# Producing the Winograd right-hand sums of w_out in DRAM during the GLA heads, and the queue that stores them

A Trainium2 kernel in Tile, reviewed for correctness before it was run.

## The reference

~~~python
import jax, jax.numpy as jnp
from jax import lax
import numpy as np
D_MODEL = 1024
BATCH = 1
SEQ = 1024
DEPTH = 1
D_MIX = 2 * D_MODEL
D_A = D_MIX // 2
D_B = D_MIX - D_A
A_GROUPS = 8
A_GROUP_DIM = D_A // A_GROUPS
A_CHUNK = 128
B_HEADS = 4
B_DK = D_B // 2 // B_HEADS
B_DV = D_B // B_HEADS
B_GATE_RANK = 16
B_GATE_TAU = 16.0
B_CHUNK = 64
D_IN = 3 * D_A + 2 * B_HEADS * B_DK + 2 * D_B + B_GATE_RANK
EPS = 1e-6
kernel_name = "hybrid_gmlp_gla_parallel_heads"
def rmsnorm(x, g):
    xf = x.astype(jnp.float32)
    y = xf * lax.rsqrt(jnp.mean(xf * xf, axis=-1, keepdims=True) + EPS)
    return (y * g.astype(jnp.float32)).astype(x.dtype)
def layernorm(x, g, b):
    xf = x.astype(jnp.float32)
    mu = jnp.mean(xf, axis=-1, keepdims=True)
    xc = xf - mu
    y = xc * lax.rsqrt(jnp.mean(xc * xc, axis=-1, keepdims=True) + EPS)
    return (y * g.astype(jnp.float32) + b.astype(jnp.float32)).astype(x.dtype)
def chunked_sgu(u, v, ln_g, ln_b, w_s, b_s):
    bsz, s = u.shape[:2]
    n = s // A_CHUNK
    vn = layernorm(v, ln_g, ln_b).reshape(bsz, n, A_CHUNK, A_GROUPS, A_GROUP_DIM)
    causal = jnp.tril(jnp.ones((A_CHUNK, A_CHUNK), dtype=bool))
    w = jnp.where(causal[None], w_s, jnp.zeros_like(w_s))
    sp = jnp.einsum('gts,bnsgc->bntgc', w, vn) + b_s.T[None, None, :, :, None]
    return u * sp.reshape(bsz, s, D_A).astype(u.dtype)
def gla_chunked(q, k, v, log_a):
    bsz, s = q.shape[:2]
    n = s // B_CHUNK
    f32 = jnp.float32
    def blk(t, d):
        return t.astype(f32).reshape(bsz, n, B_CHUNK, B_HEADS, d).transpose(0, 3, 1, 2, 4)
    q = blk(q, B_DK) * (B_DK ** -0.5)
    k = blk(k, B_DK)
    v = blk(v, B_DV)
    b = jnp.cumsum(blk(log_a, B_DK), axis=3)
    b_last = b[:, :, :, -1:, :]
    b_ref = b[:, :, :, B_CHUNK // 2 - 1:B_CHUNK // 2, :]
    qe = q * jnp.exp(b - b_ref)
    ke = k * jnp.exp(b_ref - b)
    scores = jnp.einsum('bhncd,bhnsd->bhncs', qe, ke)
    causal = jnp.tril(jnp.ones((B_CHUNK, B_CHUNK), dtype=bool))
    scores = jnp.where(causal, scores, 0.0)
    o_intra = jnp.einsum('bhncs,bhnsv->bhncv', scores, v)
    chunk_kv = jnp.einsum('bhncd,bhncv->bhndv', k * jnp.exp(b_last - b), v)
    decay = jnp.exp(b_last[:, :, :, 0, :])
    def step(state, inp):
        dec, kv = inp
        return dec[..., None] * state + kv, state
    s0 = jnp.zeros((bsz, B_HEADS, B_DK, B_DV), f32)
    _, s_prev = lax.scan(step, s0, (decay.transpose(2, 0, 1, 3), chunk_kv.transpose(2, 0, 1, 3, 4)))
    s_prev = s_prev.transpose(1, 2, 0, 3, 4)
    o_inter = jnp.einsum('bhncd,bhndv->bhncv', q * jnp.exp(b), s_prev)
    o = o_intra + o_inter
    return o.transpose(0, 2, 3, 1, 4).reshape(bsz, s, B_HEADS, B_DV)
def hybrid_layer(x, pre_g, w_in, w_a2, b_a2, a_ln_g, a_ln_b, a_w_s, a_b_s, b_norm_g, w_out, post_g):
    bsz, s, _ = x.shape
    h = rmsnorm(x, pre_g)
    z = jnp.einsum('bsd,de->bse', h, w_in)
    sizes = [D_A, D_A, D_A, B_HEADS * B_DK, B_HEADS * B_DK, D_B, D_B, B_GATE_RANK]
    cuts = np.cumsum(sizes)[:-1].tolist()
    a_u, a_v, a_gate, b_q, b_k, b_v, b_gate, b_lr = jnp.split(z, cuts, axis=-1)
    a_out = chunked_sgu(jax.nn.gelu(a_u, approximate=False), jax.nn.gelu(a_v, approximate=False),
                        a_ln_g, a_ln_b, a_w_s, a_b_s)
    a_out = a_out * jax.nn.silu(a_gate)
    gate_logit = jnp.einsum('bsr,re->bse', b_lr.astype(jnp.float32), w_a2.astype(jnp.float32)) + b_a2.astype(jnp.float32)
    log_a = jax.nn.log_sigmoid(gate_logit) / B_GATE_TAU
    o = gla_chunked(b_q.reshape(bsz, s, B_HEADS, B_DK), b_k.reshape(bsz, s, B_HEADS, B_DK),
                    b_v.reshape(bsz, s, B_HEADS, B_DV), log_a.reshape(bsz, s, B_HEADS, B_DK))
    o = rmsnorm(o, b_norm_g.reshape(B_HEADS, B_DV)).reshape(bsz, s, D_B).astype(x.dtype)
    b_out = o * jax.nn.silu(b_gate)
    mixed = jnp.concatenate([a_out, b_out], axis=-1)
    y = jnp.einsum('bse,ed->bsd', mixed, w_out)
    return x + rmsnorm(y, post_g)
def setup_inputs(seed: int = 0) -> dict:
    key = jax.random.key(seed)
    ks = jax.random.split(key, 13)
    f32 = jnp.float32
    nrm = lambda k, shp, sc: jax.random.normal(k, shp, f32) * sc
    return {
        "x": jax.random.normal(ks[0], (BATCH, SEQ, D_MODEL), f32),
        "pre_norm_g": 1.0 + nrm(ks[1], (DEPTH, D_MODEL), 0.02),
        "w_in": nrm(ks[2], (DEPTH, D_MODEL, D_IN), D_MODEL ** -0.5),
        "w_a2": nrm(ks[3], (DEPTH, B_GATE_RANK, B_HEADS * B_DK), B_GATE_RANK ** -0.5),
        "b_a2": nrm(ks[4], (DEPTH, B_HEADS * B_DK), 0.1),
        "a_ln_g": 1.0 + nrm(ks[5], (DEPTH, D_A), 0.02),
        "a_ln_b": nrm(ks[6], (DEPTH, D_A), 0.02),
        "a_w_s": nrm(ks[7], (DEPTH, A_GROUPS, A_CHUNK, A_CHUNK), A_CHUNK ** -0.5),
        "a_b_s": 1.0 + nrm(ks[8], (DEPTH, A_GROUPS, A_CHUNK), 0.02),
        "b_norm_g": 1.0 + nrm(ks[9], (DEPTH, D_B), 0.02),
        "w_out": nrm(ks[10], (DEPTH, D_MIX, D_MODEL), D_MIX ** -0.5),
        "post_norm_g": 1.0 + nrm(ks[11], (DEPTH, D_MODEL), 0.02),
    }
def reference(x, pre_norm_g, w_in, w_a2, b_a2, a_ln_g, a_ln_b, a_w_s, a_b_s, b_norm_g, w_out, post_norm_g):
    for l in range(DEPTH):
        x = hybrid_layer(x, pre_norm_g[l], w_in[l], w_a2[l], b_a2[l], a_ln_g[l], a_ln_b[l],
                         a_w_s[l], a_b_s[l], b_norm_g[l], w_out[l], post_norm_g[l])
    return x
_first_inputs = setup_inputs
def setup_inputs(seed=0):
    import zlib
    import numpy as np
    out = dict(_first_inputs(seed))
    spreads = {}
    factors = {}
    for name, (base, spread) in spreads.items():
        noise = np.random.default_rng([zlib.crc32(name.encode()), seed]).standard_normal(out[name].shape)
        drawn = base * np.exp(spread * noise) if base else spread * noise
        out[name] = __import__('jax').numpy.asarray(drawn.astype(out[name].dtype))
    for name, factor in factors.items():
        out[name] = (out[name] * factor).astype(out[name].dtype)
    return out
_narrow_inputs = setup_inputs
def setup_inputs(seed=0):
    out = dict(_narrow_inputs(seed))
    wider = {'a_ln_g': 12.0, 'a_ln_b': 12.0, 'a_b_s': 9.49, 'b_norm_g': 5.78, 'post_norm_g': 4.5}
    for name, times in wider.items():
        mean = out[name].mean()
        out[name] = (mean + times * (out[name] - mean)).astype(out[name].dtype)
    return out
_drawn_inputs = setup_inputs
def setup_inputs(seed=0):
    import zlib
    import numpy as np
    out = dict(_drawn_inputs(seed))
    spreads = {}
    factors = {}
    for name, (base, spread) in spreads.items():
        noise = np.random.default_rng([zlib.crc32(name.encode()), seed]).standard_normal(out[name].shape)
        drawn = base * np.exp(spread * noise) if base else spread * noise
        out[name] = __import__('jax').numpy.asarray(drawn.astype(out[name].dtype))
    for name, factor in factors.items():
        out[name] = (out[name] * factor).astype(out[name].dtype)
    return out
~~~

## The kernel before

This version produced NaN or inf:

~~~text
NonfiniteError: wo_d_483 has 262144 nan elements, 100%
~~~

~~~python
from contextlib import ExitStack
import concourse.bass as bass
import concourse.tile as tile
from concourse import mybir
from concourse.masks import make_identity
from concourse._compat import with_exitstack
F32 = mybir.dt.float32
F32R = mybir.dt.float32r
U8 = mybir.dt.uint8
AF = mybir.ActivationFunctionType
ALU = mybir.AluOpType
PSUM = bass.MemoryType.PSUM
P = 128
S = 1024
D = 1024
NT = S // P
KT = D // P
H = 4
DK = 128
DV = 256
G = 8
CH = 64
TAU = 16.0
EPS = 1e-6
C_U, C_V, C_G = 0, 1024, 2048
C_Q, C_K, C_BV, C_BG, C_LR = 3072, 3584, 4096, 5120, 6144
RANK = 16
@with_exitstack
def hybrid_layer(
    ctx: ExitStack,
    tc: tile.TileContext,
    x: bass.AP,
    pre_g: bass.AP,
    w_in: bass.AP,
    w_a2: bass.AP,
    b_a2: bass.AP,
    ln_g: bass.AP,
    ln_b: bass.AP,
    w_s: bass.AP,
    b_s: bass.AP,
    bn_g: bass.AP,
    w_out: bass.AP,
    post_g: bass.AP,
    out: bass.AP,
):
    nc = tc.nc
    x, out = x[0], out[0]
    pre_g, w_in, w_a2, b_a2 = pre_g[0], w_in[0], w_a2[0], b_a2[0]
    ln_g, ln_b, w_s, b_s = ln_g[0], ln_b[0], w_s[0], b_s[0]
    bn_g, w_out, post_g = bn_g[0], w_out[0], post_g[0]
    def row_bc(v, n):
        return v.rearrange("(o n) -> o n", o=1).to_broadcast([P, n])
    const = ctx.enter_context(tc.tile_pool(name="const", bufs=1))
    wts = ctx.enter_context(tc.tile_pool(name="wts", bufs=1))
    dram = ctx.enter_context(tc.tile_pool(name="dram", bufs=1, space=bass.MemoryType.DRAM))
    hps = ctx.enter_context(ExitStack())
    hp = hps.enter_context(tc.tile_pool(name="hp", bufs=1, side="right", reuse_waits="tile"))
    mixs = ctx.enter_context(ExitStack())
    mixp = mixs.enter_context(tc.tile_pool(name="mixp", bufs=1))
    psum = ctx.enter_context(tc.tile_pool(name="psum", bufs=8, space=PSUM))
    def bank():
        return psum.tile([P, 512], F32, tag="ps", name="ps")
    pending = []
    def later(fn, n=1):
        pending.append([n, fn])
    def tick():
        due = []
        for p in list(pending):
            p[0] -= 1
            if p[0] <= 0:
                pending.remove(p)
                due.append(p[1])
        for fn in due:
            fn()
    ident = const.tile([P, P], F32, name="ident")
    make_identity(nc, ident)
    LINE = 32
    neghalf = const.tile([P, LINE], F32, name="neghalf")
    nc.vector.memset(neghalf, -0.5)
    def rsqrt(dst, mean, more=None):
        if more is None:
            nc.gpsimd.tensor_scalar(out=dst, in0=mean, scalar1=EPS, scalar2=None, op0=ALU.add)
        else:
            nc.gpsimd.tensor_scalar(
                out=dst, in0=mean, scalar1=EPS, scalar2=more, op0=ALU.add, op1=ALU.add
            )
        nc.gpsimd.tensor_tensor(out=dst, in0=dst, in1=neghalf[:, : dst.shape[-1]], op=ALU.pow)
    def split(hi, lo, src, eng=None):
        nc.scalar.copy(out=hi, in_=src)
        (eng or nc.vector).tensor_tensor(out=lo, in0=src, in1=hi.bitcast(F32), op=ALU.subtract)
    def mm3(ps, a, b, start, stop, goes_on=False):
        how = {"skip_group_check": True} if goes_on else {}
        nc.tensor.matmul(ps, a[0], b[0], start=start, stop=False, **how)
        nc.tensor.matmul(ps, a[0], b[1], start=False, stop=False, **how)
        nc.tensor.matmul(ps, a[1], b[0], start=False, stop=stop, **how)
    W = 512
    def granule(shape):
        g = wts.tile([P, 2] + shape, F32R, tag="gr", name="gr", bufs=4)
        return g[:, 0], g[:, 1]
    def raw_tile(shape):
        return wts.tile([P] + shape, F32, tag="raw", name="raw", bufs=3)
    def block_a(cols, before=lambda k2: None, fine=False, early=0):
        got = []
        for k2 in range(KT // 2):
            before(k2)
            raw = raw_tile([2, W])
            c = 0
            for c0, n in cols:
                (nc.scalar if k2 < early else nc.sync).dma_start(
                    raw[:, :, c : c + n],
                    w_in[k2 * 256 : (k2 + 1) * 256, c0 : c0 + n].rearrange("(k p) c -> p k c", p=P),
                )
                c += n
            hi, lo = granule([2, W])
            if fine:
                for j in range(2):
                    split(hi[:, j], lo[:, j], raw[:, j])
            else:
                split(hi, lo, raw)
            got += [(hi[:, j], lo[:, j]) for j in range(2)]
        return got
    def block_b(cols):
        got = []
        for k4 in range(KT // 4):
            raw = raw_tile([4, 256])
            for i, c0 in enumerate(cols):
                nc.sync.dma_start(
                    raw[:, :, i * P : (i + 1) * P],
                    w_in[k4 * 512 : (k4 + 1) * 512, c0 : c0 + P].rearrange("(k p) c -> p k c", p=P),
                )
            hi, lo = granule([4, 256])
            split(hi, lo, raw)
            got += [(hi[:, j], lo[:, j]) for j in range(4)]
        return got
    hTh, hTl = (
        [hp.tile([P, 4, S], F32R, tag="q", name="hT", bufs=4) for _ in range(2)] for _ in range(2)
    )
    hp.tile([P, 56], F32, name="pad")
    def hT(k, cols):
        return hTh[k // 4][:, k % 4, cols], hTl[k // 4][:, k % 4, cols]
    def proj_tok(ts, blk):
        ps = [bank() for _ in ts]
        for k, w in enumerate(blk):
            for p, t in zip(ps, ts):
                mm3(p, hT(k, slice(t * P, (t + 1) * P)), w, k == 0, k == KT - 1)
            if k % 4 == 3:
                tick()
        return ps
    def proj_col(hf, blk, i):
        ps = bank()
        for k, (wh, wl) in enumerate(blk):
            c = slice(i * P, (i + 1) * P)
            mm3(ps, (wh[:, c], wl[:, c]), hT(k, slice(hf * 512, (hf + 1) * 512)), k == 0, k == KT - 1)
            if k % 4 == 3:
                tick()
        return ps
    def slot_b(shape, dt=F32):
        return mixp.tile(shape, dt, tag="mixB", name="mixB", bufs=3)
    v0, sg0 = slot_b([P, NT, DV]), slot_b([P, NT, DV])
    lr_raw = const.tile([P, KT, RANK], F32, name="lr_raw")
    def evac_gate(sg, src, bg):
        nc.scalar.activation(out=sg, in_=src, func=AF.Silu)
        nc.gpsimd.tensor_tensor(out=sg, in0=sg, in1=bg, op=ALU.mult)
    def first_block(ts):
        for t, p in zip(ts, proj_tok(ts, blk)):
            nc.scalar.copy(out=v0[:, t], in_=p[:, 0:DV])
            evac_gate(sg0[:, t], p[:, DV:], bg0)
    with tc.tile_pool(name="pre", bufs=2) as pre:
        xts = {}
        def load(t, n=1):
            xts[t] = pre.tile([P, D], F32, tag="xt", name="xt", bufs=3)
            for i in range(n):
                c = slice(i * D // n, (i + 1) * D // n)
                nc.sync.dma_start(xts[t][:, c], x[t * P : (t + 1) * P, c])
        def prep(t):
            xt = xts.pop(t)
            h = pre.tile([P, D], F32, tag="h", name="h", bufs=2)
            ss = pre.tile([P, LINE], F32, tag="ss", name="ss", bufs=3)
            halves = [slice(j * W, (j + 1) * W) for j in range(2)]
            if t == 0:
                for j, c in enumerate(halves):
                    nc.scalar.activation(
                        out=h[:, c], in_=xt[:, c], func=AF.Square, scale=D ** -0.5, accum_out=ss[:, j : j + 1]
                    )
            else:
                nc.scalar.activation(out=h, in_=xt, func=AF.Square, scale=D ** -0.5, accum_out=ss[:, 0:1])
            rstd = ss[:, 0:1]
            rsqrt(rstd, rstd, ss[:, 1:2] if t == 0 else None)
            for j, c in enumerate(halves):
                nc.vector.scalar_tensor_tensor(
                    out=h[:, c], in0=xt[:, c], scalar=rstd, in1=gain[:, c], op0=ALU.mult, op1=ALU.mult
                )
                pt = bank()
                for k in range(4):
                    kk = 4 * j + k
                    nc.tensor.transpose(pt[:, k * P : (k + 1) * P], h[:, kk * P : (kk + 1) * P], ident)
                ts = slice(t * P, (t + 1) * P)
                split(hTh[j][:, :, ts], hTl[j][:, :, ts], pt.rearrange("p (k c) -> p k c", k=4))
        load(0, 2)
        gain = pre.tile([P, D], F32, name="gain", bufs=1)
        nc.sync.dma_start(gain, row_bc(pre_g, D))
        prep(0)
        blk = block_a(
            ((C_BV, DV), (C_BG, DV)), lambda k2: load(1) if k2 == 2 else None, fine=True, early=2
        )
        load(2)
        bg0 = const.tile([P, DV], F32, tag="bg", name="bg0")
        nc.gpsimd.dma_start(bg0, row_bc(bn_g[0:DV], DV))
        nc.sync.dma_start(
            lr_raw, w_in[:, C_LR : C_LR + RANK].rearrange("(k p) c -> p k c", p=P)
        )
        for t in range(NT - 2):
            first_block((t,))
            if t + 3 < NT:
                load(t + 3)
            if t == 0:
                prep(1)
            prep(t + 2)
    mix_d = dram.tile([2 * H, P, S], F32, name="mix_d")
    wo_d = dram.tile([8, 4, P, 2 * W], F32, name="wo_d")
    def wout_sums(j, half):
        b = mixp.tile([P, 4, 256], F32, tag="wb", name="wb")
        hi = mixp.tile([P, 4, 256], F32R, tag="wh", name="wh")
        for i, (row, col) in enumerate(((8, 0), (8, 1), (0, 0), (0, 1))):
            c = col * W + half * 256
            nc.sync.dma_start(b[:, i], w_out[(row + j) * P : (row + j + 1) * P, c : c + 256])
        def sums():
            sub = lambda out, a, c: nc.vector.tensor_tensor(out=out, in0=a, in1=c, op=ALU.subtract)
            sub(b[:, 0], b[:, 1], b[:, 0])
            sub(b[:, 1], b[:, 3], b[:, 1])
            sub(b[:, 3], b[:, 3], b[:, 0])
            sub(b[:, 2], b[:, 2], b[:, 3])
            split(hi, b.bitcast(F32R), b)
            for part, c in ((hi.bitcast(F32), half * 256), (b, W + half * 256)):
                nc.gpsimd.dma_start(wo_d[j, :, :, c : c + 256].rearrange("i p c -> p i c"), part)
        return sums
    with tc.tile_pool(name="gla", bufs=1) as gp:
        causal = gp.tile([P, P], F32, tag="ks", name="causal")
        nc.gpsimd.memset(causal, 1.0)
        nc.gpsimd.affine_select(
            out=causal, in_=causal, pattern=[[1, P]], base=0, channel_multiplier=-1,
            compare_op=ALU.is_ge, fill=0.0,
        )
        causal_m = gp.tile([P, 4, P], U8, name="causal_m")
        for j in range(4):
            nc.vector.tensor_copy(causal_m[:, j], causal)
        seg = gp.tile([P, 512], F32, name="seg")
        nc.vector.memset(seg, 1.0)
        nc.vector.memset(seg.rearrange("p (n c) -> p n c", c=CH)[:, :, 0:1], 0.0)
        w2_raw = gp.tile([P, 512], F32, tag="ks", name="w2_raw")
        nc.gpsimd.memset(w2_raw, 0.0)
        for i in range(4):
            nc.gpsimd.dma_start(w2_raw[32 * i : 32 * i + RANK], w_a2)
        w2 = gp.tile([P, H * DK], F32R, name="w2")
        nc.scalar.copy(out=w2, in_=w2_raw)
        nc.vector.tensor_tensor(
            out=w2[32:64], in0=w2_raw[32:64], in1=w2[32:64].bitcast(F32), op=ALU.subtract
        )
        ba = gp.tile([P, LINE], F32, name="ba")[:, 0:H]
        nc.gpsimd.dma_start(ba, b_a2.rearrange("(h p) -> p h", p=P))
        scm = gp.tile([P, 4, P], F32, name="scm")
        nc.gpsimd.memset(scm, 0.0)
        w_lr = [gp.tile([P, 4, P], F32R, tag="sc" + i, name="w_lr", bufs=2) for i in "hl"]
        for r, w in enumerate(w_lr):
            nc.gpsimd.memset(w.bitcast(F32), 0.0)
            src = lr_raw[:, 4 * r : 4 * r + 4]
            for i in (0, 1, 3):
                nc.scalar.copy(out=w[:, :, 32 * i : 32 * i + RANK], in_=src)
            nc.gpsimd.tensor_tensor(
                out=w[:, :, 64 : 64 + RANK], in0=src, in1=w[:, :, 0:RANK].bitcast(F32), op=ALU.subtract
            )
        lrT = gp.tile([P, S], F32R, name="lrT")
        for hf in range(2):
            first_block((NT - 2 + hf,))
            pl = bank()
            c = slice(hf * 512, (hf + 1) * 512)
            for k in range(KT):
                for i, part in enumerate(hT(k, c)):
                    nc.tensor.matmul(
                        pl, w_lr[k // 4][:, k % 4], part,
                        start=(k == 0 and i == 0), stop=(k == KT - 1 and i == 1),
                    )
            nc.scalar.copy(out=lrT[:, c], in_=pl)
            nc.vector.tensor_tensor(
                out=lrT[96:128, c], in0=pl[96:128], in1=lrT[96:128, c].bitcast(F32), op=ALU.subtract
            )
        tt = nc.vector.tensor_tensor
        stt = nc.vector.scalar_tensor_tensor
        sc_q = DK ** -0.5
        def gates(hd, hf):
            pz = bank()
            nc.tensor.matmul(
                pz, w2[:, hd * DK : (hd + 1) * DK], lrT[:, hf * 512 : (hf + 1) * 512],
                start=True, stop=True,
            )
            bias = ba[:, hd : hd + 1]
            f = gp.tile([P, 8, CH], F32, tag="f", name="f")
            sp = f.rearrange("p n c -> p (n c)")
            nc.scalar.activation(out=sp, in_=pz, func=AF.Abs, bias=bias)
            m = gp.tile([P, 8, CH], F32, tag="m", name="m")
            mf = m.rearrange("p n c -> p (n c)")
            nc.vector.tensor_scalar(
                out=mf, in0=pz, scalar1=bias, scalar2=0.0, op0=ALU.add, op1=ALU.min
            )
            nc.scalar.activation(out=sp, in_=sp, func=AF.Exp, scale=-1.0)
            nc.scalar.activation(out=sp, in_=sp, func=AF.Ln, bias=1.0)
            tt(out=mf, in0=mf, in1=sp, op=ALU.subtract)
            b = gp.tile([P, 8, CH], F32, tag="b", name="b")
            nc.vector.tensor_tensor_scan(
                out=b.rearrange("p n c -> p (n c)"), data0=seg, data1=mf, initial=0.0,
                op0=ALU.mult, op1=ALU.add,
            )
            d = gp.tile([P, 8, CH], F32, tag="d", name="d")
            tt(
                out=d, in0=b, in1=b[:, :, CH // 2 - 1 : CH // 2].to_broadcast([P, 8, CH]),
                op=ALU.subtract,
            )
            nc.gpsimd.tensor_tensor(
                out=f, in0=b[:, :, CH - 1 : CH].to_broadcast([P, 8, CH]), in1=b, op=ALU.subtract
            )
            ke = gp.tile([P, 8, CH], F32, tag="ke", name="ke")
            nc.scalar.activation(out=ke, in_=d, func=AF.Exp, scale=-1.0 / TAU)
            nc.scalar.activation(out=d, in_=d, func=AF.Exp, scale=1.0 / TAU)
            nc.scalar.activation(out=b, in_=b, func=AF.Exp, scale=1.0 / TAU)
            nc.scalar.activation(out=f, in_=f, func=AF.Exp, scale=1.0 / TAU)
            dec = gp.tile([P, LINE, 1], F32, tag="dec", name="dec", bufs=2)[:, 0:8]
            nc.vector.tensor_copy(dec, b[:, :, CH - 1 : CH])
            dec2 = gp.tile([P, LINE, 1], F32, tag="dec2", name="dec2", bufs=3)[:, 0:4]
            tt(out=dec2, in0=dec[:, 0::2], in1=dec[:, 1::2], op=ALU.mult)
            return b, d, f, ke, dec, dec2, m
        def parts(tag, shape, bufs):
            return [gp.tile(shape, F32R, tag=tag + i, name=tag + i, bufs=bufs) for i in "hl"]
        def qk(hd, got):
            blk = block_b((C_Q + hd * DK, C_K + hd * DK))
            for hf in range(2):
                b, d, f, ke, dec, dec2, m = gates(hd, hf)
                pk = proj_col(hf, blk, 1).rearrange("p (n c) -> p n c", c=CH)
                ks = gp.tile([P, 8, CH], F32, tag="ks", name="ks")
                tt(out=ke, in0=pk, in1=ke, op=ALU.mult)
                tt(out=ks[:, 1::2], in0=pk[:, 1::2], in1=f[:, 1::2], op=ALU.mult)
                tt(out=f[:, 0::2], in0=pk[:, 0::2], in1=f[:, 0::2], op=ALU.mult)
                tt(out=ks[:, 0::2], in0=f[:, 0::2], in1=dec[:, 1::2].to_broadcast([P, 4, CH]), op=ALU.mult)
                qs = m
                pq = proj_col(hf, blk, 0).rearrange("p (n c) -> p n c", c=CH)
                stt(out=d, in0=pq, scalar=sc_q, in1=d, op0=ALU.mult, op1=ALU.mult)
                stt(out=qs[:, 0::2], in0=pq[:, 0::2], scalar=sc_q, in1=b[:, 0::2], op0=ALU.mult, op1=ALU.mult)
                stt(out=b[:, 1::2], in0=pq[:, 1::2], scalar=sc_q, in1=b[:, 1::2], op0=ALU.mult, op1=ALU.mult)
                tt(out=qs[:, 1::2], in0=b[:, 1::2], in1=dec[:, 0::2].to_broadcast([P, 4, CH]), op=ALU.mult)
                qsp = parts("qs", [P, 4, P], 2)
                split(*[p.rearrange("p j c -> p (j c)") for p in qsp], qs.rearrange("p n c -> p (n c)"), nc.gpsimd)
                kst, sc = parts("kst", [P, 4, DK], 2), parts("sc", [P, 4, P], 2)
                def products(b=b, d=d, f=f, ke=ke, ks=ks, kst=kst, sc=sc):
                    pc = bank().rearrange("p (j c) -> p j c", j=4)
                    for j in range(4):
                        c0, c1 = 2 * j, 2 * j + 1
                        nc.tensor.matmul(pc[0:64, j, 0:64], ke[:, c0], d[:, c0], start=True, stop=True)
                        nc.tensor.matmul(pc[64:128, j, 64:128], ke[:, c1], d[:, c1], start=True, stop=True)
                        nc.tensor.matmul(pc[0:64, j, 64:128], f[:, c0], b[:, c1], start=True, stop=True)
                    nc.vector.copy_predicated(scm[0:64], causal_m[0:64], pc[0:64])
                    nc.vector.copy_predicated(
                        scm[64:128, :, 64:128], causal_m[64:128, :, 64:128], pc[64:128, :, 64:128]
                    )
                    split(*sc, scm, nc.gpsimd)
                    pt = bank()
                    for j in range(4):
                        nc.tensor.transpose(
                            pt[:, j * P : (j + 1) * P],
                            ks[:, 2 * j : 2 * j + 2].rearrange("p n c -> p (n c)"), ident,
                        )
                    split(*kst, pt.rearrange("p (j c) -> p j c", j=4))
                later(products, 2 if hf == 0 else 3)
                got.append((qsp, kst, sc, dec2))
        def attend(hd, t, got, v, sg, cur):
            qsp, kst, sc, dec2 = got[t // 4]
            j = t % 4
            po = bank()
            o = po[:, 0:DV]
            prev = cur.get("parts")
            if t < NT - 1:
                pn = bank()[:, 0:DV]
                mm3(pn, [k[:, j] for k in kst], v, True, True)
                if t == 0:
                    cur["st"] = gp.tile([P, DV], F32, tag="st", name="st")
                    nc.vector.tensor_copy(cur["st"], pn)
                else:
                    stt(
                        out=cur["st"], in0=cur["st"], scalar=dec2[:, j], in1=pn,
                        op0=ALU.mult, op1=ALU.add,
                    )
                cur["parts"] = parts("st", [P, DV], 2)
                split(*cur["parts"], cur["st"])
            mm3(o, [s[:, j] for s in sc], v, True, t == 0)
            if t > 0:
                mm3(o, [q[:, j] for q in qsp], prev, False, True)
            e = t % 2
            if e == 0:
                cur["og"] = gp.tile([P, 2, DV], F32, tag="og", name="og", bufs=2)
                cur["oss"] = gp.tile([P, LINE], F32, tag="oss", name="oss", bufs=2)[:, 0:2]
            og, oss = cur["og"], cur["oss"]
            nc.scalar.activation(
                out=og[:, e], in_=o, func=AF.Square, scale=DV ** -0.5, accum_out=oss[:, e : e + 1]
            )
            tt(out=og[:, e], in0=o, in1=sg, op=ALU.mult)
            if e == 1:
                rsqrt(oss, oss)
                for i in range(2):
                    nc.vector.tensor_scalar_mul(og[:, i], og[:, i], oss[:, i : i + 1])
                def out(t=t, og=og, mx=cur["mx"], hd=hd):
                    pt = bank()
                    ptv = pt.rearrange("p (e t c) -> p e t c", t=2, e=2)
                    for i in range(2):
                        for k in range(2):
                            nc.tensor.transpose(ptv[:, k, i], og[:, i, k * P : (k + 1) * P], ident)
                    nc.scalar.copy(
                        out=mx[:, :, (t - 1) * P : (t + 1) * P],
                        in_=pt.rearrange("p (e n) -> p e n", e=2),
                    )
                    if t % 4 == 3:
                        c = slice((t - 3) * P, (t + 1) * P)
                        nc.gpsimd.dma_start(
                            mix_d[2 * hd : 2 * hd + 2, :, c].rearrange("e p c -> p e c"), mx[:, :, c]
                        )
                later(out, 4 if t == NT - 1 else 3)
        def new_mix():
            return {"mx": slot_b([P, 2, S])}
        got = []
        qk(0, got)
        cur = new_mix()
        def first(t, got=got, cur=cur):
            v = parts("v", [P, DV], 2)
            split(*v, v0[:, t], nc.gpsimd)
            attend(0, t, got, v, sg0[:, t], cur)
        for t in range(NT):
            later(lambda t=t: first(t), 1 + t)
        units = [(j, half) for j in range(8) for half in range(2)]
        sums = None
        for hd in range(1, H):
            bg = const.tile([P, DV], F32, tag="bg", name="bg")
            nc.gpsimd.dma_start(bg, row_bc(bn_g[hd * DV : (hd + 1) * DV], DV))
            got = []
            qk(hd, got)
            cur = new_mix()
            blk = block_a(((C_BV + hd * DV, DV), (C_BG + hd * DV, DV)))
            for t in range(NT):
                (pv,) = proj_tok((t,), blk)
                v = parts("v", [P, DV], 2)
                split(*v, pv[:, 0:DV])
                sg = gp.tile([P, DV], F32, tag="sg", name="sg", bufs=2)
                evac_gate(sg, pv[:, DV:], bg)
                later(lambda t=t, got=got, v=v, sg=sg, cur=cur, hd=hd: attend(hd, t, got, v, sg, cur))
                if sums:
                    sums()
                sums = wout_sums(*units.pop(0)) if False else None
        blk = block_a(((C_V, 512),))
        pv_first = []
        for t in range(2):
            pv_first += proj_tok((t,), blk)
    mixs.close()
    vnp = ctx.enter_context(tc.tile_pool(name="vnp", bufs=1))
    vn = [vnp.tile([P, NT, 256], F32, name=f"vn{j}") for j in range(4)]
    def mixed_a(g, hf):
        return vn[g // 2][:, 4 * hf : 4 * hf + 4, (g % 2) * P : (g % 2 + 1) * P]
    with tc.tile_pool(name="sgu", bufs=1) as sp_:
        ht = {
            i: [sp_.tile([P, 4, W], F32R, name=f"ht{i}{p}") for p in "hl"] for i in ("1", "2", "-4")
        }
        for i, kh, hf in (("b11", 0, 0), ("b12", 0, 1), ("3", 0, 1), ("b21", 1, 0), ("b22", 1, 1)):
            ht[i] = [p[kh][:, :, hf * W : (hf + 1) * W] for p in (hTh, hTl)]
        def wide():
            return sp_.tile([P, W], F32, tag="u", name="u", bufs=4)
        vtt = nc.vector.tensor_tensor
        def whole(name, k):
            x = wide()
            vtt(out=x, in0=ht[name][0][:, k].bitcast(F32), in1=ht[name][1][:, k].bitcast(F32), op=ALU.add)
            return x
        def minus(a, b, out):
            vtt(out=out, in0=a, in1=b, op=ALU.subtract)
        def sums_h(k):
            part = lambda i: [p[:, k] for p in ht[i]]
            b11, b12 = whole("b11", k), whole("b12", k)
            minus(b12, b11, b12)
            split(*part("1"), b12)
            b22 = whole("b22", k)
            minus(b22, b12, b22)
            split(*part("2"), b22)
            b21 = whole("b21", k)
            minus(b21, b22, b21)
            split(*part("-4"), b21)
        def third_sum_h(k):
            b22, b12 = whole("b22", k), whole("b12", k)
            minus(b22, b12, b22)
            split(*[p[:, k] for p in ht["3"]], b22)
        sums_at = ((0, 5), (0, 7), (1, 1), (1, 3))
        wsr = wts.tile([P, G, P], F32, tag="raw", name="wsr", bufs=3)
        nc.gpsimd.dma_start(wsr, w_s.rearrange("g t s -> t g s"))
        nc.gpsimd.affine_select(
            out=wsr, in_=wsr, pattern=[[0, G], [-1, P]], base=0, channel_multiplier=1,
            compare_op=ALU.is_ge, fill=0.0,
        )
        q = sp_.tile([P, G, P], F32, name="q")
        nc.gpsimd.dma_start(
            q.rearrange("p g t -> p (g t)"), row_bc(b_s.rearrange("g t -> (g t)"), G * P)
        )
        gb = sp_.tile([P, 4, G], F32, name="gb")
        nc.gpsimd.dma_start(gb[:, 0], ln_g.rearrange("(g p) -> p g", p=P))
        nc.gpsimd.dma_start(gb[:, 1], ln_b.rearrange("(g p) -> p g", p=P))
        stats = sp_.tile([P, NT, 4, 6], F32, name="stats")
        wsT = sp_.tile([P, G, P], F32, name="wsT")
        for i in range(2):
            if i == 1:
                blk = block_a(((C_V + 512, 512),))
            for n, t in enumerate(range(NT) if i == 0 else (4, 5, 6, 7, 0, 1, 2, 3)):
                pv = pv_first[t] if i == 0 and t < 2 else proj_tok((t,), blk)[0]
                for j in range(2):
                    vt = vn[2 * i + j][:, t]
                    nc.scalar.activation(out=vt, in_=pv[:, j * 256 : (j + 1) * 256], func=AF.Gelu)
                    nc.vector.bn_stats(out=stats[:, t, 2 * i + j], in_=vt)
                if (i, n) == (0, 4):
                    for r in range(2):
                        pt = bank()
                        for g in range(4):
                            nc.tensor.transpose(pt[:, g * P : (g + 1) * P], wsr[:, 4 * r + g], ident)
                        nc.scalar.copy(
                            out=wsT[:, 4 * r : 4 * r + 4], in_=pt.rearrange("p (g c) -> p g c", g=4)
                        )
                if (i, n) in sums_at:
                    sums_h(sums_at.index((i, n)))
                if i == 1 and n >= 4:
                    third_sum_h(n - 4)
                if (i, n) == (1, 2):
                    ones = wide()[:, 0:P]
                    nc.vector.memset(ones, 1.0)
                    for r in range(2):
                        pt = bank()
                        nc.tensor.matmul(
                            pt, ones, wsT[:, 4 * r : 4 * r + 4].rearrange("p g t -> p (g t)"),
                            start=True, stop=True,
                        )
                        for g in range(4 * r, 4 * r + 4):
                            nc.vector.scalar_tensor_tensor(
                                out=q[:, g], in0=pt[:, (g % 4) * P : (g % 4 + 1) * P],
                                scalar=gb[:, 1, g : g + 1], in1=q[:, g], op0=ALU.mult, op1=ALU.add,
                            )
        mv = sp_.tile([P, NT, 4], F32, name="mv")[:, :, 0:2]
        for t in range(NT):
            nc.vector.bn_aggr(out=mv[:, t], in_=stats[:, t].rearrange("p a b -> p (a b)"))
        rs = sp_.tile([P, LINE, 1], F32, name="rs")[:, 0:NT]
        rsqrt(rs.rearrange("p t o -> p (t o)"), mv[:, :, 1])
        def norm(j):
            for t in range(NT):
                nc.vector.tensor_scalar(
                    out=vn[j][:, t], in0=vn[j][:, t], scalar1=mv[:, t, 0:1], scalar2=rs[:, t],
                    op0=ALU.subtract, op1=ALU.mult,
                )
        def gating(g):
            for hf in range(2):
                pt = bank().rearrange("p (c t) -> p c t", c=4)
                part = mixed_a(g, hf)
                for c in range(4):
                    nc.tensor.matmul(pt[:, c], part[:, c], wsT[:, g], start=True, stop=True)
                nc.vector.scalar_tensor_tensor(
                    out=part, in0=pt, scalar=gb[:, 0, g : g + 1],
                    in1=q[:, g : g + 1].to_broadcast([P, 4, P]), op0=ALU.mult, op1=ALU.add,
                )
                for u in waiting.pop((g, hf), []):
                    nc.vector.tensor_tensor(out=part, in0=part, in1=u, op=ALU.mult)
            ready.add(g)
        def block_s(g):
            cols = (C_U + g * P, C_G + g * P)
            raws = []
            for kh in range(2):
                raw = raw_tile([4, 2, P])
                for i, c0 in enumerate(cols):
                    nc.sync.dma_start(
                        raw[:, :, i], w_in[kh * 512 : (kh + 1) * 512, c0 : c0 + P].rearrange("(k p) c -> p k c", p=P)
                    )
                raws.append(raw)
            (a11, a21), (a12, a22) = [[r[:, :, i] for i in range(2)] for r in raws]
            got = {}
            def pair(*names):
                hi, lo = granule([2, 4, P])
                for i, n in enumerate(names):
                    got[n] = (hi[:, i], lo[:, i])
                return hi, lo
            hi, lo = pair("a11", "a12")
            split(hi[:, 0], lo[:, 0], a11)
            split(hi[:, 1], lo[:, 1], a12)
            s = raw_tile([2, 4, P])
            vtt(out=s[:, 1], in0=a21, in1=a22, op=ALU.add)
            minus(s[:, 1], a11, s[:, 0])
            split(*pair("s2", "s1"), s)
            minus(a12, s[:, 0], a12)
            minus(a11, a21, a11)
            hi, lo = pair("s3", "s4")
            split(hi[:, 0], lo[:, 0], a11)
            split(hi[:, 1], lo[:, 1], a12)
            hi, lo = pair("a22", "")
            split(hi[:, 0], lo[:, 0], a22)
            return got
        def product_h(ps, a, b, first):
            for k in range(4):
                mm3(ps, [p[:, k] for p in a], [p[:, k] for p in b], first and k == 0, k == 3, not first)
            tick()
        waiting, ready = {}, set()
        norm(0)
        for g in range(G):
            a = block_s(g)
            bx, bz, bw = bank(), bank(), bank()
            done = {}
            def give(hf, u, g=g):
                if g in ready:
                    part = mixed_a(g, hf)
                    vtt(out=part, in0=part, in1=u.rearrange("p (c t) -> p c t", c=4), op=ALU.mult)
                else:
                    waiting.setdefault((g, hf), []).append(u.rearrange("p (c t) -> p c t", c=4))
            product_h(bx, a["a11"], ht["b11"], True)
            c11 = wide()
            nc.scalar.copy(out=c11, in_=bx)
            product_h(bz, a["a12"], ht["b21"], True)
            vtt(out=c11, in0=bz, in1=c11, op=ALU.add)
            if g >= 1:
                gating(g)
            product_h(bx, a["s2"], ht["2"], False)
            c12 = wide()
            nc.scalar.copy(out=c12, in_=bx)
            product_h(bw, a["s1"], ht["1"], True)
            c22 = wide()
            nc.scalar.copy(out=c22, in_=bw)
            product_h(bx, a["s3"], ht["3"], False)
            vtt(out=c22, in0=bx, in1=c22, op=ALU.add)
            if g == 0:
                gating(0)
            product_h(bw, a["s4"], ht["b22"], False)
            vtt(out=c12, in0=bw, in1=c12, op=ALU.add)
            for hf, c in enumerate((c11, c12)):
                nc.scalar.activation(out=c, in_=c, func=AF.Gelu)
                give(hf, c)
            if g in (0, 1, 2):
                norm(g + 1)
            product_h(bx, a["a22"], ht["-4"], False)
            nc.scalar.activation(out=c22, in_=c22, func=AF.Silu)
            give(1, c22)
            c21 = wide()
            nc.scalar.activation(out=c21, in_=bx, func=AF.Silu)
            give(0, c21)
        first_raw = raw_tile([2, W])
        nc.sync.dma_start(first_raw, mix_d[0:2, :, 0:512].rearrange("j p c -> p j c"))
        first_a = granule([2, 4, P])
        split(*[p.rearrange("p j t c -> p j (t c)") for p in first_a], first_raw)
    hps.close()
    with tc.tile_pool(name="outp", bufs=1, side="right", reuse_waits="tile") as op:
        vtt = nc.vector.tensor_tensor
        small = op.tile([P, 4 * LINE], F32, name="small")
        pog = op.tile([P, D], F32, name="pog")
        nc.gpsimd.dma_start(pog, row_bc(post_g, D))
        a12, a22 = ([mixed_a(j, hf) for j in range(8)] for hf in range(2))
        a11 = []
        a21 = []
        def from_mix(j, hf):
            a = op.tile([P, 4, P], F32, name=f"a{hf}{j}")
            nc.sync.dma_start(
                a.rearrange("p t c -> p (t c)"), mix_d[j, :, hf * 512 : (hf + 1) * 512]
            )
            return a
        def left(j, what):
            if what == "a11":
                a11.append(from_mix(j, 0))
                return a11[j]
            if what == "s1":
                a21.append(from_mix(j, 1))
                vtt(out=a21[j], in0=a21[j], in1=a22[j], op=ALU.add)
                return a21[j]
            if what == "s2":
                vtt(out=a11[j], in0=a21[j], in1=a11[j], op=ALU.subtract)
                return a11[j]
            if what == "s4":
                vtt(out=a21[j], in0=a12[j], in1=a11[j], op=ALU.subtract)
                return a21[j]
            if what == "s3":
                vtt(out=a11[j], in0=a22[j], in1=a11[j], op=ALU.subtract)
                return a11[j]
            return {"a12": a12, "a22": a22}[what][j]
        sums_at = {"t1": 0, "t3": 1, "-t4": 2, "t2": 3}
        blocks_at = {"b11": (8, 0), "b21": (0, 0), "b22": (0, 1)}
        def right(j, what):
            if what in sums_at:
                g = wts.tile([P, 2, 2, W], F32R, tag="gr", name="gr", bufs=4)
                nc.sync.dma_start(
                    g.rearrange("p k h c -> p k (h c)").bitcast(F32),
                    wo_d[j : j + 2, sums_at[what]].rearrange("k p c -> p k c"),
                )
                return [(g[:, i, 0], g[:, i, 1]) for i in range(2)]
            row, col = blocks_at[what]
            raw = raw_tile([2, W])
            r = slice((row + j) * P, (row + j + 2) * P)
            nc.sync.dma_start(
                raw, w_out[r, col * W : (col + 1) * W].rearrange("(k p) c -> p k c", p=P)
            )
            hi, lo = granule([2, W])
            split(hi, lo, raw)
            return [(hi[:, i], lo[:, i]) for i in range(2)]
        def product(ps, l, r, first, done=None):
            held = []
            for j in range(8):
                if j % 2 == 0:
                    b = right(j, r)
                if l == "a11" and j < 2:
                    a11.append(from_mix(j, 0))
                    a = [p[:, j] for p in first_a]
                else:
                    a = tuple(op.tile([P, 4, P], F32R, tag="a" + i, name="a" + i, bufs=6) for i in "hl")
                    split(*a, left(j, l))
                held.append((j, a, b[j % 2]))
                if done and j in (4, 5, 6):
                    continue
                for t in range(4):
                    for i, a, bb in held:
                        mm3(ps[t], [m[:, t] for m in a], bb, first and i == 0, i == 7, not first)
                    if done and j == 7:
                        done(t)
                held = []
        def sum_sq(ss, src):
            junk = op.tile([P, W], F32, tag="junk", name="junk")
            nc.scalar.activation(
                out=junk, in_=src, func=AF.Square, scale=D ** -0.5, accum_out=ss
            )
        C0, C1 = slice(0, W), slice(W, D)
        y = [[op.tile([P, D], F32, name=f"y{hf}{t}") for t in range(4)] for hf in range(2)]
        ss = [[small[:, 8 * hf + 2 * t : 8 * hf + 2 * t + 2] for t in range(4)] for hf in range(2)]
        def residual(hf, t):
            xr = op.tile([P, D], F32, tag="xr", name="xr", bufs=4)
            nc.gpsimd.dma_start(xr, x[(4 * hf + t) * P : (4 * hf + t + 1) * P, :])
            return xr
        def finish(hf, t, xr, pieces):
            r = slice((4 * hf + t) * P, (4 * hf + t + 1) * P)
            rstd = small[:, 16 + 4 * hf + t : 17 + 4 * hf + t]
            rsqrt(rstd, ss[hf][t][:, 0:1], ss[hf][t][:, 1:2])
            for i, c in enumerate(pieces):
                nc.vector.scalar_tensor_tensor(
                    out=y[hf][t][:, c], in0=y[hf][t][:, c], scalar=rstd, in1=xr[:, c],
                    op0=ALU.mult, op1=ALU.add,
                )
                (nc.sync, nc.scalar)[i % 2].dma_start(out[r, c], y[hf][t][:, c])
        u = [bank() for _ in range(4)]
        product(u, "a11", "b11", True)
        for t in range(4):
            nc.scalar.copy(out=y[0][t][:, C0], in_=u[t])
        v = [bank() for _ in range(4)]
        product(v, "s1", "t1", True)
        for t in range(4):
            nc.scalar.copy(out=y[1][t][:, C1], in_=v[t])
        product(u, "s2", "t2", False)
        for t in range(4):
            nc.scalar.copy(out=y[0][t][:, C1], in_=u[t])
        product(v, "s4", "b22", False)
        for t in range(4):
            vtt(out=y[0][t][:, C1], in0=v[t], in1=y[0][t][:, C1], op=ALU.add)
            sum_sq(ss[0][t][:, 1:2], y[0][t][:, C1])
        product(u, "s3", "t3", False)
        xrs = [residual(0, t) for t in range(4)]
        op.tile([P, 56], F32, name="pad")
        for t in range(4):
            vtt(out=y[1][t][:, C1], in0=u[t], in1=y[1][t][:, C1], op=ALU.add)
            sum_sq(ss[1][t][:, 1:2], y[1][t][:, C1])
            vtt(out=y[1][t][:, C1], in0=y[1][t][:, C1], in1=pog[:, C1], op=ALU.mult)
        v = [bank() for _ in range(4)]
        product(v, "a12", "b21", True)
        for t in range(4):
            vtt(out=y[0][t][:, C0], in0=v[t], in1=y[0][t][:, C0], op=ALU.add)
            sum_sq(ss[0][t][:, 0:1], y[0][t][:, C0])
            vtt(out=y[0][t], in0=y[0][t], in1=pog, op=ALU.mult)
            finish(0, t, xrs[t], (slice(0, D),))
        xrs = [residual(1, t) for t in range(4)]
        def done(t):
            sum_sq(ss[1][t][:, 0:1], u[t])
            vtt(out=y[1][t][:, C0], in0=u[t], in1=pog[:, C0], op=ALU.mult)
            finish(1, t, xrs[t], (C1, C0))
        product(u, "a22", "-t4", False, done)
_INS = ["x", "pre_norm_g", "w_in", "w_a2", "b_a2", "a_ln_g", "a_ln_b", "a_w_s", "a_b_s",
        "b_norm_g", "w_out", "post_norm_g"]
def kernel(**inputs):
    import numpy as _np
    import concourse.bacc as _bacc
    import concourse.tile as _tile
    from concourse import mybir as _mybir
    from concourse.bass_utils import run_bass_kernel_spmd as _run
    nc = _bacc.Bacc("TRN2", target_bir_lowering=False, num_devices=1)
    arrays, args = {}, []
    for name in _INS:
        a = _np.ascontiguousarray(inputs[name])
        arrays[f"in_{name}_dram"] = a
        args.append(nc.dram_tensor(f"in_{name}_dram", a.shape, _mybir.dt.from_np(a.dtype), kind="ExternalInput").ap())
    args.append(nc.dram_tensor("out_0_dram", (1, S, D), F32, kind="ExternalOutput").ap())
    with _tile.TileContext(nc, schedule_with_timeline_sim=True) as tc:
        hybrid_layer(tc, *args)
    r = _run(nc, [arrays], core_ids=[0])
    return r.results[0]["out_0_dram"]
~~~

## The change

The output projection uses a seven-product Winograd scheme whose right-hand combinations T1, T3, -T4 and T2 are computed ahead of time, split into fp32r high and low parts, and parked in the DRAM tile `wo_d`. This version runs that precomputation in sixteen small units spread over the token loops of heads 1 to 3. Each unit's loads are issued one trip before its arithmetic, so that they overlap the attention work. The two stores of each unit go out on the sync queue instead of the GpSimd queue.

~~~diff
--- before.py
+++ after.py
@@ -231,9 +231,9 @@
             sub(b[:, 3], b[:, 3], b[:, 0])
             sub(b[:, 2], b[:, 2], b[:, 3])
             split(hi, b.bitcast(F32R), b)
             for part, c in ((hi.bitcast(F32), half * 256), (b, W + half * 256)):
-                nc.gpsimd.dma_start(wo_d[j, :, :, c : c + 256].rearrange("i p c -> p i c"), part)
+                nc.sync.dma_start(wo_d[j, :, :, c : c + 256].rearrange("i p c -> p i c"), part)
         return sums
     with tc.tile_pool(name="gla", bufs=1) as gp:
         causal = gp.tile([P, P], F32, tag="ks", name="causal")
         nc.gpsimd.memset(causal, 1.0)
@@ -449,9 +449,9 @@
                 evac_gate(sg, pv[:, DV:], bg)
                 later(lambda t=t, got=got, v=v, sg=sg, cur=cur, hd=hd: attend(hd, t, got, v, sg, cur))
                 if sums:
                     sums()
-                sums = wout_sums(*units.pop(0)) if False else None
+                sums = wout_sums(*units.pop(0)) if t < 6 and units else None
         blk = block_a(((C_V, 512),))
         pv_first = []
         for t in range(2):
             pv_first += proj_tok((t,), blk)
~~~

## The check

The check is the build for the chip, then a run in the instruction-level simulator with its race detector on. The run must end, and the outputs must be finite and agree with the reference within bounds. The ways it can end:

A. it passes
B. a data race: two accesses to the same memory (SBUF, PSUM or DRAM) that nothing orders, a PSUM bank conflict among them
C. a semaphore race: a wait that different increments can meet, or an increment or clear that is not ordered with a wait and can change what the wait sees
D. deadlock or hang: instructions wait on each other for ever, whether the build finds the cycle, the simulator stops, or the run times out
E. NaN or inf turns up in an output or on the way
F. wrong values: finite, but they differ from the reference by more than the check allows
G. a read of memory that was never written or still holds another tile's data, or an access out of bounds
H. the build refuses the kernel: no space, an operand or instruction that the hardware rules do not allow, or a check of the builder such as low-precision accumulation
I. the chip stops the program with an error

## The review, before the run

**Coverage of `wo_d`.** The previous version read it unwritten. `units` holds 8 × 2 = 16 entries. The guard `t < 6 and units` pops 6 in head 1, 6 in head 2 and 4 in head 3.
- Each returned closure runs on the next trip through `if sums: sums()`. The last of heads 1 and 2 runs at t=6, and head 3's last runs at t=4, so no closure is lost at a head's end.
- A unit stores `half * 256` (hi) and `W + half * 256` (lo) for all four `i`. The two halves fill columns 0..1023 of every `wo_d[j, i]`, so no element stays NaN.

**Algebra.** The loads give b0=b11, b1=b12, b2=b21, b3=b22.
- The four `sub` calls leave T1, b22-b12=T3, b21-T2=-T4 and T2 in slots 0, 1, 2, 3. This matches `sums_at = {"t1": 0, "t3": 1, "-t4": 2, "t2": 3}`.
- On the left, `s3` is a22-S2 = a11-a21, because `a11` already holds S2. `s4` is a12-S2.
- The results are C11=P1+P2, C12=P1+P6+P5+P3, C22=P1+P6+P7+P5 and C21=P1+P6+P7-P4. All four are right.

**Layout and dtype.** `right` loads `p k (h c)` with 512 hi columns followed by 512 lo columns, the same order as the stores. Both DMA ends are F32 (`hi.bitcast(F32)` and `b`), so no cast is asked of the sync queue. As the Trainium skill's DMA page has it, a casting DMA would have to go through GpSimd. The largest source row is (8+7)·128+127 = 2047, in range.

**Slots wb and wh, one buffer each.** Unit n's subtractions, split and stores precede unit n+1's loads in program order, so a slot's last use always precedes the next first write. The in-place `split(hi, b.bitcast(F32R), b)` has ScalarE read `b` before VectorE overwrites it, and Tile tracks that. The sync queue may stall on a store, but the order is a linearisation of the dependencies, so this costs time and closes no cycle.

**SBUF space.** `mixp` grows from 24 to 32 KiB.
- GLA phase: const 2176 + wts 45056 + hp 65760 + mixp 32768 + gla 64000 = 209760 bytes.
- SGU phase, which already built: 2176 + 45056 + 65760 + 32768 + 66688 = 212448 bytes. The new peak is lower.
- `vnp` is 32 KiB, so it now lies exactly over `mixp`.

**DRAM ordering.** `wo_d` is a Tile-managed DRAM tile. Each read of `wo_d[j : j + 2, ...]` overlaps eight earlier store DMAs, and Tile puts their completion waits on the read. `mix_d` already depends on the same mechanism.

**PSUM.** u and v take four banks each, 8 of 8. The second v set waits for the first to be evacuated. Continued groups use start=False on banks opened by their own start=True. ScalarE and VectorE reads of one bank are ordered by Tile.

**Final product.** `held` keeps j=4..7, which is 4 of 6 `ah`/`al` slots and 2 of 4 `gr` slots. All of `out` is written.

**Least trusted place.** `later(out, 4 if t == NT - 1 else 3)` for head 3. `attend` for t=7 runs on the first of the four ticks given by `pv_first`, and `out` then counts 4→3→2→1. It therefore fires inside the SGU phase, after the `gla` and `mixp` pools have closed, and it touches `og` and `mx`.
- Releases depend on all accessors, so `vn` writes wait for it. It needs one bank while about three are held, so no cycle forms.
- The earlier version had the same path and reached the `wo_d` read. Only the overlay geometry has moved, by 8 KiB.

**Numerics.** Three fp32r products per term with one Winograd level stay close to fp32. The SGU projection uses the same scheme.

Chances: A 86%, B 3%, C 1%, D 3%, E 1%, F 2%, G 2%, H 2%, I 0%.

Forecast: A

## The result

The version passed the check.

## Why

The earlier run names what was missing. It stopped with "wo_d_483 has 262144 nan elements, 100%". One read in `right`, `wo_d[j : j + 2, sums_at[what]]`, covers 2 × 128 × 1024 = 262144 elements, so a whole read found nothing written. The cause is in its code: `wout_sums(*units.pop(0)) if False else None` never calls the producer.

**Coverage.** The new guard is `if t < 6 and units`. There are 16 units, and the three heads take 6, 6 and 4.
- A unit popped on one trip runs on the next through `if sums: sums()`. The last closures run at t=6 in heads 1 and 2 and at t=4 in head 3, so none is dropped.
- With `t < 5` only 15 units would be taken. Unit (7, 1) would stay unwritten, and columns 256..511 and 768..1023 of every `wo_d[7, i]` would still be NaN (not run).

**Order of the sums.** `sub(b[:, 0], b[:, 1], b[:, 0])` must read b12 before `sub(b[:, 1], b[:, 3], b[:, 1])` overwrites it. The slots end as T1, T3, -T4, T2, as `sums_at` expects. Swapping the first two lines would give finite wrong values (not run).

**Layout.** Each unit stores the high part at `half * 256` and the low part at `W + half * 256`. `right` reads 512 high columns, then 512 low ones. Both sides of the store are F32, so the sync queue is asked for no cast.

**The single `wb` and `wh` slots.** `if sums: sums()` stands before the line that loads the next unit. The old unit's subtractions, split and stores therefore precede the new first write in code. Tile holds that write until the old accesses are done. Inside a unit, `split(hi, b.bitcast(F32R), b)` reads `b` on ScalarE before VectorE overwrites it, and Tile tracks that pair too.

**DRAM.** Each read of `wo_d` overlaps eight stores: two `j`, two halves, two parts. Stores and reads both use `nc.sync`, but sharing a queue does not order them. `wo_d` is a tile of the `dram` pool, so Tile tracks the dependency and supplies the waits. The run with the race detector on agrees.

**Space.** The two new tiles add 8 KiB to `mixp`, making 32 KiB. The GLA phase comes to 209760 bytes, below the 212448 of the SGU phase, which had already been built.

**The late `out` of head 3.** `attend` for t=7 runs on the first of the four ticks that the `pv_first` projections give. Its `out`, queued with 4, has 1 left when they end and fires on the next tick. That tick lies in the SGU phase, after `mixs.close()`. The passing run shows that this neither deadlocks nor corrupts `mx` with the enlarged pool.

**Not settled.** Two edits came together. With the producer switched off, the old `nc.gpsimd.dma_start` store never executed, and no run shows the units enabled with stores on GpSimd. The evidence therefore shows that enabling the units was needed, and not whether moving the queue was. Neither timing nor the numerical margin is shown.

## On a chip

The pass leaves open whether the waits Tile generated hold up on silicon: by the Trainium skill's page "DMA: Bandwidth & Descriptors", two DMAs on one queue are not ordered, and a read of written data needs the full completion semaphore. The `wo_d` reads rest wholly on such waits, and no chip run is shown.

## The review in hindsight

The forecast was right. The deciding step was the coverage count: 6, 6 and 4 units, each closure run one trip later, and two halves by two parts filling all 1024 columns. That removes the cause of the earlier NaN. The algebra of `sums` and the check of `s3` against the overwritten `a11` closed two routes to wrong values.

One closing argument was thin. For the late `out`, the review said "It needs one bank while about three are held, so no cycle forms." Banks are only one of the resources.

In code order, the Gelu writes into `vn` for the two `pv_first` tiles come before the tick that runs `out`. Those writes and the `nc.scalar.copy` into `mx` share ScalarE, and `vn` lies over the closed `mixp`. Such a Gelu write must wait for a copy that stands later in the code on its own engine. The absence of a cycle then needs the scheduler to place the copy first. The review did not name this reordering; the run settled the question.

## What to carry to other kernels

When a precomputation is switched on through a list of units and a loop guard, count the units taken over all outer trips, and check that the last deferred closure still has a trip to run on. Then compare the union of the stored slices with every slice the consumer reads. When an error gives a count of bad elements, match it to the size of one read: here it pointed straight at a consumer whose producer never ran.
